# A change to a kernel

A Trainium2 kernel in raw Bass. Each change is traced through the code before it is run; then its result is given, and at the end why.

## The inputs

From the reference program:

~~~python
D_MODEL = 1024
BATCH = 1
SEQ = 256
DEPTH = 1
D_MIX = D_MODEL
N_GROUPS = 4
GROUP_W = D_MIX // N_GROUPS
A_HEADS = 4
A_QK_DIM = GROUP_W // A_HEADS // 2
A_V_DIM = 2 * A_QK_DIM
B_HEADS = 4
B_HEAD_DIM = GROUP_W // B_HEADS
MOBA_BLOCK = 256
MOBA_TOPK = 3
C_HEADS = 4
C_V_DIM = GROUP_W // C_HEADS
C_K_DIM = C_V_DIM // 2
GLA_RANK = 16
GLA_TAU = 16.0
GLA_CHUNK = 64
D_WIDTH = GROUP_W
D_BLOCKS = 4
D_BLOCK_DIM = D_WIDTH // D_BLOCKS
CONV_W = 4
LRU_C = 8.0
N_EXPERTS = 32
TOP_K = 4
D_FF = D_MODEL
SWIGLU_ALPHA = 1.702
SWIGLU_LIMIT = 7.0
MOE_BLOCK = 128
Q_BLOCK = 128
EPS = 1e-6
A_Q = A_HEADS * 2 * A_QK_DIM
A_K = A_HEADS * 2 * A_QK_DIM
A_V = A_HEADS * A_V_DIM
B_Q = GROUP_W
B_K = GROUP_W
B_V = GROUP_W
C_Q = C_HEADS * C_K_DIM
C_K = C_HEADS * C_K_DIM
C_V = C_HEADS * C_V_DIM
C_G = GLA_RANK
C_R = C_HEADS * C_V_DIM
D_X = D_WIDTH
D_G = D_WIDTH
D_IN = A_Q + A_K + A_V + B_Q + B_K + B_V + C_Q + C_K + C_V + C_G + C_R + D_X + D_G
DEPTH_2 = 2
SSD_EXPAND = 2
def setup_inputs(seed=0):
    out = dict(first_inputs(seed))
    for name, value in second_inputs(seed + 1).items():
        if name != "x":
            out[name + "_2"] = value
    return out
def setup_inputs(seed=0):
    import zlib
    import numpy as np
    out = dict(_drawn_inputs(seed))
    spreads = {}
    factors = {'a_q_gain': 4.051,
     'a_k_gain': 4.673,
     'a_lam_k1': 3.68,
     'a_lam_q2': 200.0,
     'a_out_gain': 3.04,
     'b_q_gain': 8.0,
     'b_k_gain': 8.0,
     'c_b_g': 3.78,
     'c_out_gain': 4.027,
     'd_conv_b': 2.675,
     'd_b_a': 30.257,
     'd_b_x': 8.0,
     'router_b': 2.974,
     'exp_b_up': 8.0,
     'exp_b_down': 8.0,
     'ffn1_post_g_2': 3.593,
     'mix_post_g_2': 2.726,
     'ssd_d_2': 4.616,
     'ssd_norm_g_2': 3.051,
     's5_lambda_re_2': 64.0,
     's5_lambda_im_2': 24.496,
     's5_b_re_2': 34.368,
     's5_b_im_2': 35.064,
     's5_c_re_2': 34.488,
     's5_c_im_2': 34.488,
     's5_log_step_2': 25.68,
     'ffn2_pre_g_2': 4.119,
     'ffn2_post_g_2': 16.505}
    for name, (base, spread) in spreads.items():
        noise = np.random.default_rng([zlib.crc32(name.encode()), seed]).standard_normal(out[name].shape)
        drawn = base * np.exp(spread * noise) if base else spread * noise
        out[name] = __import__('jax').numpy.asarray(drawn.astype(out[name].dtype))
    for name, factor in factors.items():
        out[name] = (out[name] * factor).astype(out[name].dtype)
    return out
~~~

## The kernel

This version passes the check below. Parts that the changes do not touch are left out, as marked.

~~~python
from contextlib import ExitStack
import concourse.bass as bass
from concourse import mybir
P = 128
D = 1024
TOK = 256
TT = TOK // P
KT = D // P
W = 256
SLOTS = 6
TILES12 = 12 // SLOTS
NE = 32
TOPK = 4
BT = 64
OVER = 16
# ... lines 16 to 19 left out
ESLOTS = 6
# ... lines 21 to 55 left out
def build(nc, a, out, upto=99):
    ctx = ExitStack()
    with ctx:
        def sb(name, shape, dt=F32):
            return ctx.enter_context(nc.sbuf_tensor(name, shape, dt))
        sems = {}
        def sem(name):
            if name not in sems:
                sems[name] = ctx.enter_context(nc.semaphore(name))
            return sems[name]
        ctx.enter_context(nc.allow_non_contiguous_dma(reason="small vectors and state matrices"))
        with nc.sbuf_tensor("ring_lower", [P, SLOTS, 2048], F32R) as ring_lower:
            pass
        ring = sb("ring", [P, SLOTS, 2048])
# ... lines 70 to 88 left out
        AW = 21568 + 12288
        with nc.sbuf_tensor("arena", [P, AW], F32) as arena:
            pass
        with ExitStack() as second:
            def alias(name, n, dt=F32):
                return second.enter_context(nc.sbuf_tensor(name, [P, n], dt))
            u_both = alias("u_both", 4096, F32R)
            ya_lower = alias("ya_lower", 4096, F32R)
# ... lines 97 to 102 stand in the diff
        w_upper = sb("w_upper", [P, 6144], F32R)
        y5_lower = sb("y5_lower", [P, 2048], F32R)
# ... lines 105 to 111 left out
        ps = ctx.enter_context(nc.psum_tensor("ps", [P, 8, 512], F32))
        def view(at, *shape, of=arena):
            n = 1
            for s in shape:
                n *= s
            assert at + n <= of.shape[1], (at, shape)
            v = of[:, at:at + n]
            if len(shape) == 2:
                v = v.rearrange("p (a b) -> p a b", b=shape[1])
            elif len(shape) == 3:
                v = v.rearrange("p (a b c) -> p a b c", b=shape[1], c=shape[2])
            return v
        def col(t, c):
            return t[:, c:c + 1]
        def bank(b, *shape):
            v = ps[:, b, :]
            n = 1
            for s in shape:
                n *= s
            v = v[:, 0:n]
            if len(shape) == 2:
                v = v.rearrange("p (a b) -> p a b", b=shape[1])
            elif len(shape) == 3:
                v = v.rearrange("p (a b c) -> p a b c", b=shape[1], c=shape[2])
            return v
        uT = view(0, KT, TOK)
        mean32 = view(33728, P)
        w_ready = [sem(f"w_ready{s}") for s in range(SLOTS)]
        w_used = sem("w_used")
        def load_tile(sp, T, rnd, src, by_rows=False):
# ... lines 142 to 144 left out
            sp.wait_ge(w_used, number + 1)
            sp.sem_inc(sem("slots_taken"), 1)
# ... lines 147 to 153 left out
        def load_slot(sp, T, rnd, src, width=None):
            s = T % SLOTS
            rounds = rnd + T // SLOTS
            sp.wait_ge(w_used, rounds * SLOTS + s + 1)
            sp.sem_inc(sem("slots_taken"), 1)
            dst = ring[:, s, :] if width is None else ring[:, s, :].rearrange("p (j n) -> p j n", n=width)
            sp.dma_start(dst, src).then_inc(w_ready[s], 16)
        EAT = 21440
        e_ready = [sem(f"e_ready{s}") for s in range(ESLOTS // 2)]
        e_used = sem("e_used")
        o_ready = [sem(f"o_ready{s}") for s in range(ESLOTS // 2)]
        FREE_SLOTS = 4
# ... lines 166 to 168 left out
        def each_pair(eng, body, first=0):
# ... lines 170 to 190 left out
        def eslot(k):
            return view(EAT + 2048 * k, 2048)
# ... lines 193 to 198 left out
        def skip_tile(sp, T, rnd):
            s = T % SLOTS
            sp.wait_ge(w_used, (rnd + T // SLOTS) * SLOTS + s + 1)
            sp.sem_inc(w_ready[s], 16)
        def landed(pe, T, rnd):
            pe.wait_ge(w_ready[T % SLOTS], (rnd + T // SLOTS + 1) * 16)
        def multiplied(eng, T, rnd):
            eng.wait_ge(w_used, (rnd + T // SLOTS + 1) * SLOTS + T % SLOTS + 1)
        def wcols(T):
            return ring[:, T % SLOTS, :].rearrange("p (k n) -> p k n", n=W)
        def wrows(T):
            return ring[:, T % SLOTS, :].rearrange("p (j n) -> p j n", n=D)
# ... lines 211 to 218 stand in the diff
        L_U5 = L_FFN1 + 3 * NCH
        L_Z = L_U5 + 4
# ... lines 221 to 244 left out
        c_col = small[:, 176:184]
        def sp_program(sp):
# ... lines 247 to 265 stand in the diff
                T += 1
            skip_tile(sp, T_MOE - 1, 0)
# ... lines 268 to 273 left out
            def up_loads(count, e, odd, first=False, ks=range(0, ESLOTS, 2)):
                for k in ks:
                    if count is None:
                        sp.wait_ge(w_used, (T_WOUT1 + 3) // SLOTS * SLOTS + SLOTS + (T_WOUT1 + 3) % SLOTS + 1)
                        if k == 4:
                            sp.wait_ge(sem("router_step"), 4)
                    else:
                        sp.wait_ge(e_used, count + k + 2 if first is False else ESLOTS)
                    sp.sem_inc(sem("slots_taken"), 1)
# ... lines 283 to 288 left out
            def late_loads(b, e, ks=range(0, SLOTS, 2)):
                for T in [T_MOE + k for k in ks]:
                    s = T % SLOTS
                    sp.wait_ge(w_used, (b + T // SLOTS) * SLOTS + s + 2)
                    sp.sem_inc(sem("slots_taken"), 1)
                    sp.sem_inc(w_ready[s + 1], 16)
                    dst = ring[:, s:s + 2, :]
                    if T == T_MOE:
                        sp.dma_start(dst, up_pairs(e)[ESLOTS // 2]).then_inc(w_ready[s], 16)
# ... lines 298 to 365 left out
        eps = small[:, 249:250]
        one = small[:, 250:251]
        zero = small[:, 253:254]
        def pre_norm_act(act):
# ... lines 370 to 373 left out
            nc.scalar.activation(ss[:, 2:4], ss[:, 0:2], ACT.Sqrt, bias=eps, scale=1.0 / D).then_inc(
# ... lines 375 to 391 left out
        def post_norm_act(act, half, p, done):
            bias, scale = (eps_half, 4.0 / D) if half else (eps, 1.0 / D)
# ... lines 394 to 397 left out
            nc.scalar.activation(ss[:, 2:3], ss[:, 0:1], ACT.Sqrt, bias=bias, scale=scale).then_inc(sem("branch_rms"), 1)
# ... lines 399 to 407 left out
            nc.scalar.activation(ss[:, 3:4], ss_rest, ACT.Sqrt, bias=ss_part, scale=scale).then_inc(
# ... lines 409 to 426 left out
        def rms_act(act, n):
            for t in range(TT):
# ... lines 429 to 434 left out
                nc.scalar.activation(ss[:, 2 + t:3 + t], ss[:, t:t + 1], ACT.Sqrt, bias=eps, scale=1.0 / D).then_inc(
# ... lines 436 to 463 left out
        def mix_u_act(act, n, gain, shift=None):
            for k in (2, 3, 6, 7):
                src = turned(act, n, k)
                nc.scalar.activation(uT[:, k, :], src, ACT.Identity, bias=shift(k) if shift else zero,
                                     scale=gain(k)).then_inc(sem("u_bank57"), 1)
        def mix_u_dve(dve, n, gain, shift=None):
            for k in (0, 1, 4, 5):
# ... lines 471 to 475 left out
                ins.then_inc(sem("u_bank46"), 1)
        def u_strip(pe, i, k):
            pe.wait_ge(sem("u_bank57" if k & 2 else "u_bank46"), i * 4 + k // 4 * 2 + k % 2 + 1)
        def feature_tile(pe, T, rnd, b, rhs, part=None, strip=None):
            landed(pe, T, rnd)
            w = wcols(T)
            for m in range(2):
                for k in range(KT):
                    if strip and m == 0:
                        strip(k)
                    ins = nc.tensor.matmul(bank(b, 2, TOK)[:, m, :], w[:, k, m * P:(m + 1) * P], rhs[:, k, :],
                                           start=(k == 0 and (part is None or (part == 0 and m == 0))),
                                           stop=(k == KT - 1 and part != 0),
                                           skip_group_check=part is not None)
            return ins.then_inc(w_used, 1)
        NSPLIT, NUPPER, NPARTS = 32, 10, 8
# ... lines 492 to 497 stand in the diff
                    return T + s - first
            return L_XBC + s
        def split_upper(act, li, s, rnd):
            T = tile_of(s)
            landed(act, T, rnd)
            if s > 1:
                multiplied(act, tile_of(s - 2), rnd)
# ... lines 505 to 515 stand in the diff
            for m in range(2):
                c = slice(m * P, m * P + P)
                for k in range(KT):
                    ins = passes_mm(bank(b, 2, TOK)[:, m, :], wh[:, k, c], wl[:, k, c], uh[:, k, :], ul[:, k, :],
                                    True, k == 0 and (part is None or (part == 0 and m == 0)),
                                    k == KT - 1 and part != 0, part is not None)
            ins.then_inc(w_used, 1)
        def split_token_tile(pe, li, s, outs, uh, ul, last, counts):
            wh, wl = split_weights(pe, li, s, W)
            for t, ks in ((0, range(6)), (1, range(6)), (0, (6, 7)), (1, (6, 7))) if counts else (
# ... lines 526 to 528 left out
                ts = slice(t * P, t * P + P)
# ... lines 530 to 534 left out
            ins.then_inc(w_used, 1)
        def token_tile(pe, T, rnd, outs, lhs):
            landed(pe, T, rnd)
            w = wcols(T)
            for t in range(TT):
                for k in range(KT):
                    ins = nc.tensor.matmul(outs[t], lhs[:, k, t * P:(t + 1) * P], w[:, k, :],
                                           start=(k == 0), stop=(k == KT - 1))
            return ins.then_inc(w_used, 1)
# ... lines 544 to 591 left out
        SQ = view(6144, 8, TOK)
# ... lines 593 to 690 left out
        def mod_act(act):
            act.wait_ge(sem("c_in"), 16)
# ... lines 693 to 709 stand in the diff
            multiplied(act, T + KT - 1, 0)
            for q in range(4):
                r = slice(32 * q, 32 * q + 1)
                ins = nc.scalar.activation(mod_rows[r, n, :], bank(b, 512)[r, :], ACT.Copy)
            ins.then_inc(sem("mod_rows"), 1)
# ... lines 715 to 726 left out
        def mod_pe(pe):
            pe.sem_inc(sem("tile_mm"), 1)
# ... lines 729 to 740 left out
        glow = view(20608, TOK)
        NF = len(WIN1_FEATURE)
# ... lines 743 to 756 left out
        RG = view(12800, 2, 2, TOK)
        clam = small[:, 92:98]
# ... lines 759 to 776 stand in the diff
                sem("gla_mm"), 1)
            for w in range(2):
# ... lines 779 to 781 left out
            ins.then_inc(sem("gla_mm"), 1)
            feature(pe, 3, 1)
            feature(pe, 4, 2)
# ... lines 785 to 787 left out
            ins.then_inc(sem("gla_mm"), 1)
# ... lines 789 to 794 left out
            ins.then_inc(sem("gla_mm"), 1)
# ... lines 796 to 802 left out
            pe.wait_ge(sem("qk_rms"), 2)
# ... lines 804 to 813 left out
            ins.then_inc(sem("gla_mm"), 1)
            token(pe, 2, 1)
        def gla_out_pe(pe):
            pe.wait_ge(sem("gla_step"), 4)
            pe.wait_ge(sem("act_gates"), 2)
            for hp in range(2):
# ... lines 820 to 825 left out
                for c in range(1, NCK):
                    cs = slice(64 * c, 64 * c + 64)
                    ins = nc.tensor.matmul(o[:, cs],
                                           SBD[:, c - 1, 2 * hp:2 * hp + 2, :].rearrange("p h e -> p (h e)"),
# ... lines 830 to 836 stand in the diff
                ins = nc.tensor.matmul(bank(7, 2, TOK)[:, t, :], mean64[:], OG2[:, t, :], start=True, stop=True)
# ... lines 838 to 843 stand in the diff
                v.tensor_scalar(DX_c[:, t, :], bank(2, 2, TOK)[:, t, :], col(vec1, cw + 6 + t),
                                col(vec1, V1["d_conv_b"] + t), ALU.mult, ALU.add)
            for lag in (1, 2, 3):
                dve.drain()
                for t in range(2):
                    v.scalar_tensor_tensor(
                        out=DX_c[:, t, lag:], in0=bank(2, 2, TOK)[:, t, 0:TOK - lag],
                        scalar=col(vec1, cw + 2 * (3 - lag) + t), in1=DX_c[:, t, lag:], op0=ALU.mult, op1=ALU.add)
            multiplied(dve, T_WIN1 + 1, 0)
# ... lines 853 to 858 stand in the diff
            lam_dve(dve)
            v.tensor_scalar(clam[:, 4:6], lamc, 0.0, None, ALU.min)
            v.memset(attS, 0.0)
            dve.wait_ge(sem("lru_outputs"), 1)
            dve.drain()
            v.tensor_tensor(clam[:, 4:6], clam[:, 4:6], clam[:, 2:4], ALU.subtract)
# ... lines 865 to 885 stand in the diff
        def gla_out_dve(dve):
            dve.wait_ge(sem("gla_mm"), 6)
            for j in range(2):
                ins = nc.vector.tensor_copy(OG[:, j, :], bank((4, 7)[j], TOK))
            ins.then_inc(sem("heads_out_raw"), 1)
        def v_token(dve, n, b, j):
# ... lines 892 to 897 stand in the diff
            nc.scalar.activation(clam[:, 2:4], clam[:, 0:2], ACT.Exp, scale=-1.0)
            act.drain()
            nc.scalar.activation(clam[:, 2:4], clam[:, 2:4], ACT.Ln, bias=one).then_inc(sem("lru_outputs"), 1)
            def squares(n):
# ... lines 902 to 908 stand in the diff
            nc.scalar.activation(E[:, 1, :], E[:, 1, :], ACT.Exp, scale=-1.0)
            act.drain()
            nc.scalar.activation(E[:, 1, :], E[:, 1, :], ACT.Ln, bias=one).then_inc(sem("decay_exps"), 1)
            act.wait_ge(sem("gla_mm"), 2)
            for w, b in enumerate(("d_b_a", "d_b_x")):
                for t in range(2):
                    ins = nc.scalar.activation(RG[:, w, t, :], bank(5 + w, 2, TOK)[:, t, :], ACT.Sigmoid,
# ... lines 916 to 939 stand in the diff
            act.wait_ge(sem("heads_out_mean"), 1)
            nc.scalar.activation(OG2, bank(7, 2, TOK), ACT.Sqrt, bias=eps).then_inc(sem("heads_out_rms"), 1)
# ... lines 942 to 946 left out
        def qk_norm_pe(pe):
            pe.wait_ge(sem("qk_squares"), 4)
            for t in range(8):
                ins = nc.tensor.matmul(bank(t // 2, 2, TOK)[:, t % 2, :], mean32 if t < 4 else mean64[:],
                                       SQ[:, t, :], start=True, stop=True)
            ins.then_inc(sem("qk_mean"), 1)
        def lam_dve(dve):
            dve.wait_ge(sem("small1_in"), SMALL1_IN)
            nc.vector.tensor_tensor(lamv[:, 0, :], lamv[:, 0, :], lamv[:, 1, :], ALU.mult)
            nc.vector.tensor_tensor(lamv[:, 2, :], lamv[:, 2, :], lamv[:, 3, :], ALU.mult)
            dve.drain()
# ... lines 958 to 966 stand in the diff
                                                     in1=SQ[:, t, :], op0=ALU.mult, op1=ALU.mult)
            ins.then_inc(sem("qk_ready"), 1)
            nc.vector.tensor_tensor(lam[:, 3:4], lam[:, 1:2], lam[:, 0:1], ALU.subtract)
# ... lines 970 to 973 left out
        def attention_pe(pe):
# ... lines 975 to 989 left out
            for r in range(3):
                if r == 1:
# ... lines 992 to 998 stand in the diff
                    scores(2)
                elif r == 2:
# ... lines 1001 to 1027 left out
        def attention_dve(dve):
            def read(r):
# ... lines 1030 to 1042 left out
                scale = (32 if r < 2 else 64) ** -0.5
                nc.vector.tensor_scalar(nmx_of[r % 2], mx, -scale, None, ALU.mult).then_inc(sem("row_max"), 1)
# ... lines 1045 to 1087 left out
        def attention_act(act):
            for r in range(3):
                S, nmx, sums = S_of[r % 2], nmx_of[r % 2], sums_of[r % 2]
                act.wait_ge(sem("row_max"), r + 1)
                scale = (32 if r < 2 else 64) ** -0.5
                for q, c in ((0, slice(0, P)), (1, slice(P, 384))):
                    for i in range(4):
                        j = 4 * q + i
                        ins = nc.scalar.activation(S[:, i, c], S[:, i, c], ACT.Exp, bias=nmx[:, j:j + 1],
                                                   scale=scale, accum_out=sums[:, j:j + 1])
                ins.then_inc(sem("exps"), 1)
# ... lines 1099 to 1105 stand in the diff
            nc.scalar.activation(QK[:, 4:6, :], bank(3, 2, TOK), ACT.Sqrt, bias=eps).then_inc(sem("heads_out_rms"), 1)
        def gla_decays_dve(dve):
            dve.wait_ge(sem("decay_exps"), 1)
            nc.vector.scalar_tensor_tensor(out=G, in0=G, scalar=0.0, in1=E[:, 1, :], op0=ALU.min,
                                           op1=ALU.subtract)
# ... lines 1111 to 1133 left out
            dve.wait_ge(sem("gla_mm"), 3)
            nc.vector.tensor_copy(KDT, bank(7, 2, P)).then_inc(sem("gla_step"), 1)
            dve.wait_ge(sem("gla_mm"), 4)
# ... lines 1137 to 1143 left out
            dve.wait_ge(sem("gla_mm"), 5)
# ... lines 1145 to 1176 left out
        def lru_scan_dve(dve):
            dve.wait_ge(sem("lru_outputs"), 4)
            nc.vector.tensor_tensor(RG[:, 1, :, :], RG[:, 1, :, :], OC2, ALU.mult)
            dve.drain()
            for t in range(2):
# ... lines 1182 to 1187 stand in the diff
            for ks in (range(2, KT), range(2)):
                if ks[0] == 0:
# ... lines 1190 to 1193 left out
                for t in range(TT):
                    for k in ks:
                        ins = nc.tensor.matmul(bank(2 * t, 2, W)[:, 0, :], yT[:, k, t * P:(t + 1) * P], w[:, k, :],
                                               start=(k == 2), stop=(k == 1), skip_group_check=True)
            ins.then_inc(w_used, 1)
            for n in range(1, 4):
# ... lines 1200 to 1207 left out
                ins.then_inc(w_used, 1)
            landed(pe, T_MOE - 1, 0)
            multiplied(pe, T_MOE - 2, 0)
            pe.sem_inc(w_used, 1)
# ... lines 1212 to 1270 left out
        def router_act(act):
            act.wait_ge(sem("router_step"), 1)
            nc.scalar.activation(R[:, 0, :, :], R[:, 0, :, :], ACT.Exp).then_inc(sem("h_rows"), 1)
# ... lines 1274 to 1279 left out
        def router_dve(dve):
# ... lines 1281 to 1305 left out
            nc.vector.tensor_tensor(R[:, 0, :, :], L, m8[:, :, 0:1].to_broadcast([P, TT, NE]),
                                    ALU.subtract).then_inc(sem("router_step"), 1)
# ... lines 1308 to 1404 left out
        def overflow_dve(dve):
# ... lines 1406 to 1442 left out
            nc.vector.tensor_scalar(of[:, 2, :], of[:, 2, :], float(BT), None, ALU.mult).then_inc(sem("blocks"), 1)
# ... lines 1444 to 1453 left out
        def passes_mm(out_, wh, wl, xh, xl, w_is_lhs, start, stop, skip):
            for n, (w_, x_) in enumerate(((wh, xh), (wh, xl), (wl, xh))):
                ins = nc.tensor.matmul(out_, w_ if w_is_lhs else x_, x_ if w_is_lhs else w_,
                                       start=start and n == 0, stop=stop and n == 2, skip_group_check=skip)
            return ins
# ... lines 1459 to 1473 left out
        of = view(7684, 5, OVER)
# ... lines 1475 to 1488 left out
        def experts_pe(pe):
# ... lines 1490 to 1529 left out
            def up(b, at, half, turn, keep):
                pos, odd, loads = at
# ... lines 1532 to 1535 left out
                for k in range(KT):
                    T = T_MOE + k - ESLOTS
                    if turn == 0:
                        if k >= ESLOTS:
                            landed(pe, T - T % 2, pos)
# ... lines 1541 to 1547 stand in the diff
                        ins = up_slice(ring[:, T % SLOTS, :], k, half)
                    if not keep:
                        ins.then_inc(e_used if k < ESLOTS else w_used, 1)
# ... lines 1551 to 1567 left out
            def down(b, at, turn, keep):
                pos = at[0]
                pe.wait_ge(sem("hidden_t"), b + 1)
                for c in range(4):
# ... lines 1572 to 1575 left out
                    if not keep:
                        ins.then_inc(w_used, 1)
# ... lines 1578 to 1630 left out
            pe.sem_inc(sem("xe_moved"), 1)
# ... lines 1632 to 1646 left out
        def experts_act(act):
            def copy_picked(count, dst, b=B_PICK):
                act.wait_ge(sem("picked"), count)
                nc.scalar.activation(dst, bank(b, HALF), ACT.Copy).then_inc(sem("picked_read"), 1)
            def sigmoid(b, dst=X_sig):
                act.wait_ge(sem("expert_gate"), b + 1)
                nc.scalar.activation(dst, X_gate, ACT.Sigmoid, scale=1.702).then_inc(sem("expert_sigmoid"), 1)
            def hidden_copy(b, at):
                act.wait_ge(sem("hidden_turned"), b + 1)
                nc.scalar.activation(hidden_t.rearrange("p c h n -> p (c h n)"), bank(at, HALF), ACT.Copy).then_inc(
                    sem("hidden_t"), 1)
            def scat_copy(b):
                act.wait_ge(sem("put_mm"), b + 1)
                nc.scalar.activation(scat, bank(B_TURN, TOK), ACT.Copy).then_inc(sem("scat_ready"), 1)
            def y_copy():
                nc.scalar.activation(y_sb, bank(B_PICK, HALF), ACT.Copy).then_inc(sem("y_copied"), 1)
            def block(b, pos, first_y, picks, dst, moved=False):
# ... lines 1664 to 1670 left out
                if moved:
                    nc.scalar.activation(xe_low, xe_next, ACT.Copy).then_inc(sem("xe_moved"), 1)
# ... lines 1673 to 1693 left out
        def experts_dve(dve):
# ... lines 1695 to 1703 left out
            dve.sem_inc(sem("sel_g_turned"), 1)
# ... lines 1705 to 1713 left out
            def block(b, pos, kept, chosen_next, second=False):
# ... lines 1715 to 1734 left out
                if kept is not None:
                    dve.sem_inc(sem("bias_ready"), 1)
# ... lines 1737 to 1853 left out
        WH = [w_upper[:, 2048 * k:2048 * k + 2048] for k in range(3)]
        WL = [w_lower[:, 2048 * k:2048 * k + 2048] for k in range(3)]
# ... lines 1856 to 1859 left out
        def ffn_up_pe(pe, T, T0, rnd, b, strip=None):
            multiplied(pe, T, rnd)
            k3 = (T - T0) % 3
            wh, wl = (w[k3].rearrange("p (k n) -> p k n", n=W) for w in (WH, WL))
# ... lines 1864 to 1885 left out
        def ffn_down_pe(pe, T, T0, rnd, count, par, last):
# ... lines 1887 to 1889 left out
            wh, wl = (w[k3].rearrange("p (j n) -> p j n", n=D) for w in (WH, WL))
            def half(j, t, hs_=(0, 1)):
                ts = slice(t * P, t * P + P)
# ... lines 1893 to 1915 left out
        def ffn_pe(pe, T0, r, nf):
            def strip(k):
# ... lines 1918 to 1940 left out
        def ffn_act(act, T0, r, nf, n, gain, extra=None):
# ... lines 1942 to 1958 left out
            def chunk(c, c4, rnd, last):
                first = 3 * c + 2
# ... lines 1961 to 1976 left out
        def ffn_dve(dve, T0, r, nf, n, gain, extra=None):
# ... lines 1978 to 1995 left out
            def chunk(c, c4, rnd, last):
                first, par = 3 * c + 2, c4 % 2
# ... lines 1998 to 2014 left out
        def u5_pe(pe, li, r):
            def strip(k):
# ... lines 2017 to 2141 left out
        def s5_turned(act, li, i, dst):
            for k in range(4):
                act.wait_ge(sem("s5_turned"), li * 13 + 4 * i + k + 1)
                ins = nc.scalar.activation(dst[k // 2][:, 4 * (k % 2):4 * (k % 2) + 4, :], bank(4 + k, 4, P), ACT.Copy,
                                           scale=-1.0 if i == 0 and k >= 2 else 1.0)
# ... lines 2147 to 2423 left out
        def proj_act(act, li, r):
# ... lines 2425 to 2431 left out
            nc.scalar.activation(YH, y5, ACT.Copy).then_inc(sem("mix_upper"), 1)
# ... lines 2433 to 2438 left out
            for n in range(12):
                multiplied(act, L_XBC + n, r)
                split_upper(act, li, S_XBC + n + 2, r)
                for t in range(2):
                    f = 2 * n + t
                    ins = nc.scalar.activation(xbc[:, f, :], bank(xbc_bank(n), 2, TOK)[:, t, :], ACT.Identity,
                                               bias=col(vec2, cb_ + f), scale=col(vec2, cw + 72 + f))
                ins.then_inc(sem("xbc_first"), 1)
                if n == 1:
                    act.wait_ge(sem("dt_mm"), li * 2 + 1)
                    nc.scalar.activation(dt_cols, bank(4, TOK), ACT.Copy).then_inc(sem("dt_act"), 1)
# ... lines 2450 to 2454 left out
                if n == 6:
                    act.drain()
                    nc.scalar.activation(ab, ab, ACT.Ln, bias=one).then_inc(sem("dt_act"), 1)
# ... lines 2458 to 2462 left out
                if n == 8:
                    act.wait_ge(sem("acum_mm"), li + 1)
                    nc.scalar.activation(sum_parts[:], bank(4, TOK), ACT.Copy).then_inc(sem("sum_upper"), 1)
# ... lines 2466 to 2470 left out
        def proj_dve(dve, li, r):
            cw = V2["conv_w"]
            lower_parts(dve, li, 1, XUL, uT, XUH).then_inc(sem("mix_parts"), 1)
# ... lines 2474 to 2499 left out
            def running_sums():
# ... lines 2501 to 2508 left out
                nc.vector.tensor_tensor(sum_parts[96:128], sum_rest[96:128], sum_parts[96:128].bitcast(F32),
                                        ALU.subtract).then_inc(sem("dt_sums"), 1)
# ... lines 2511 to 2538 left out
        rms = [view(26688 + TOK * g, TOK) for g in range(3)] + [view(3584, TOK)]
        def ssd_pe(pe, li, r):
            pe.wait_ge(sem("xbc_silu"), li * 12 + 12)
            def mean(g):
# ... lines 2543 to 2546 left out
                if g:
                    pe.wait_ge(sem("ya_rms"), li * 4 + g)
# ... lines 2549 to 2605 left out
        def ssd_dve(dve, li, r):
            v = nc.vector
            dt = dts[:, 0]
            def out_of(u):
# ... lines 2610 to 2613 left out
                                           in1=bank(2, 2, TOK)[:, i, :], op0=ALU.mult, op1=ALU.add)
                dve.drain()
                v.tensor_tensor(z[:, 2 * u:2 * u + 2, :], z[:, 2 * u:2 * u + 2, :],
# ... lines 2617 to 2624 stand in the diff
                ins.then_inc(sem("ya_ready"), 1)
                dve.drain()
            def add_squares(g):
# ... lines 2628 to 2688 left out
            split_lower(dve, li, S_WOUT + 2)
            split_lower(dve, li, S_WOUT + 3)
            multiplied(dve, L_WOUT + 2, r)
            ffn_first_lower(dve, L_FFN2, li * 2 + 1)
        def ssd_act(act, li, r):
            def square(u):
                act.wait_ge(sem("ya_part"), li * 8 + u + 1)
                f = slice(2 * u, 2 * u + 2)
# ... lines 2697 to 2703 stand in the diff
                nc.scalar.activation(AH[:, h, :], z[:, h, :], ACT.Copy).then_inc(sem("mix_upper"), 1)
            split_upper(act, li, S_GLU + 2, r)
            for u in range(8):
                if 0 < u < 5:
                    split_upper(act, li, S_GLU + 3 + u, r)
                elif u > 5:
                    split_upper(act, li, S_BA + u - 6, r)
# ... lines 2711 to 2720 left out
                nc.scalar.activation(M, M, ACT.Exp, scale=-1.0).then_inc(sem("decayed"), 1)
# ... lines 2722 to 2737 left out
            def merged_upper(n):
                act.wait_ge(sem("merged"), li * 4 + n + 1)
                t = slice(2 * n, 2 * n + 2)
                nc.scalar.activation(CH[:, t, :], ga[:, t, :], ACT.Copy).then_inc(sem("mix_upper"), 1)
# ... lines 2742 to 2858 left out
        def _(pe):
# ... lines 2860 to 2868 left out
            if upto >= 3:
                for li in range(LAYERS):
# ... lines 2871 to 2881 left out
                    for n in range(NPAD):
                        landed(pe, L_PAD + n, r)
                        multiplied(pe, L_PAD + n - 1, r)
                        pe.sem_inc(w_used, 1)
# ... lines 2886 to 2899 left out
~~~

## The check

Each version is built for the chip and then run in the instruction-level simulator with its race detector on. The run must end, and the outputs must be finite and agree with the reference within bounds. A version can fail by a data race, a semaphore race, a deadlock, NaN or inf, wrong values, a read of memory that it has not written, or a refusal by the build. The simulator fills memory that was never written with NaN and refuses most reads of bytes that still belong to an earlier tile.

## Change 1, to the kernel above

~~~diff
--- before.py
+++ after.py
@@ -97,6 +97,9 @@
             ya_upper = alias("ya_upper", 4096, F32R)
             alias("second_12288", 2048)
             merged_lower = alias("merged_lower", 2048, F32R)
+        with ExitStack() as third:
+            third.enter_context(nc.sbuf_tensor("third_0", [P, 21440], F32))
+            front = third.enter_context(nc.sbuf_tensor("front", [P, 8192], F32R))
         sb("arena_0", [P, 2048])
         u_upper = sb("u_upper", [P, 2048], F32R)
         sb("arena_4096", [P, 8192])
@@ -211,8 +214,7 @@
         T_ADA = 0
         T_WIN1 = 8
         T_ADA2 = T_WIN1 + len(WIN1_FEATURE) + len(WIN1_TOKEN)
-        EARLY = 4
-        T_WOUT1 = T_ADA2 + 16 - EARLY
+        T_WOUT1 = T_ADA2 + 16 + 2
         T_MOE = T_WOUT1 + 5
         T_L = T_MOE + 6 * NE
         L_FFN1 = T_L
@@ -247,19 +249,18 @@
             sp.sem_inc(w_used, SLOTS)
             sp.dma_start(c_col, a["c"].rearrange("a (k p) -> p (a k)", p=P)).then_inc(sem("c_in"), 16)
             sp.dma_start(x[:], a["x"].rearrange("a (t p) d -> p (a t) d", p=P)).then_inc(sem("x_in"), 16)
-            def ada_rows(T, c0, first=0):
-                for k in range(first, KT):
-                    load_slot(sp, T + k - first, 0, a["ada_w"][0, k * P:(k + 1) * P, c0:c0 + 2048])
+            def ada_rows(T, c0):
+                for k in range(KT):
+                    load_slot(sp, T + k, 0, a["ada_w"][0, k * P:(k + 1) * P, c0:c0 + 2048])
             ada_rows(T_ADA, 0)
             T = T_WIN1
             for n, c0 in enumerate(WIN1_FEATURE + WIN1_TOKEN):
                 load_tile(sp, T, 0, a["w_in"][0, :, c0:c0 + W])
                 T += 1
-                if n == 5:
-                    for k in range(EARLY):
-                        sp.dma_start(eslot(k), a["ada_w"][0, k * P:(k + 1) * P, 2048:4096]).then_inc(e_ready[k // 2], 16)
-            ada_rows(T_ADA2, 2048, EARLY)
-            ada_rows(T_ADA2 + KT - EARLY, 4096)
+            ada_rows(T_ADA2, 2048)
+            ada_rows(T_ADA2 + KT, 4096)
+            for T in (T_WOUT1 - 2, T_WOUT1 - 1):
+                skip_tile(sp, T, 0)
             T = T_WOUT1
             for n in range(4):
                 load_tile(sp, T, 0, a["w_out"][0, :, n * W:(n + 1) * W])
@@ -492,6 +493,23 @@
         BA_ORDER = ((0, 0), (1, 0), (0, 1), (1, 1), (2, 0), (2, 1), (3, 0), (3, 1))
         S_XBC, S_GLU, S_BA, S_WOUT = 0, 12, 20, 28
         MWH = [w_lower[:, 0:2048], w_lower[:, 2048:4096]]
+        NFRONT = 10
+        FH_W = [front[:, 0:2048], front[:, 2048:4096]]
+        FUH, FUL = view(4096, KT, TOK, of=front), view(6144, KT, TOK, of=front)
+        def front_upper(act, f):
+            T = T_WIN1 + 1 + f
+            landed(act, T, 0)
+            if f > 1:
+                multiplied(act, T - 2, 0)
+            nc.scalar.activation(FH_W[f % 2], ring[:, T % SLOTS, :], ACT.Copy).then_inc(sem("split_upper"), 1)
+        def front_lower(dve, f):
+            slot = (T_WIN1 + 1 + f) % SLOTS
+            dve.wait_ge(sem("split_upper"), f + 1)
+            nc.vector.tensor_tensor(ring_lower[:, slot, :], ring[:, slot, :], FH_W[f % 2].bitcast(F32),
+                                    ALU.subtract).then_inc(sem("split_lower"), 1)
+        def front_weights(pe, f):
+            pe.wait_ge(sem("split_lower"), f + 1)
+            return (w.rearrange("p (k n) -> p k n", n=W) for w in (FH_W[f % 2], ring_lower[:, (T_WIN1 + 1 + f) % SLOTS, :]))
         def tile_of(s):
             for first, T in ((S_WOUT, L_WOUT), (S_BA, L_BA), (S_GLU, L_GLU)):
                 if s >= first:
@@ -505,11 +523,11 @@
             nc.scalar.activation(MWH[s % 2], ring[:, T % SLOTS, :], ACT.Copy).then_inc(sem("split_upper"), 1)
         def split_lower(dve, li, s):
             slot = tile_of(s) % SLOTS
-            dve.wait_ge(sem("split_upper"), li * NSPLIT + s + 1)
+            dve.wait_ge(sem("split_upper"), NFRONT + li * NSPLIT + s + 1)
             nc.vector.tensor_tensor(ring_lower[:, slot, :], ring[:, slot, :], MWH[s % 2].bitcast(F32),
                                     ALU.subtract).then_inc(sem("split_lower"), 1)
         def split_weights(pe, li, s, n):
-            pe.wait_ge(sem("split_lower"), li * NSPLIT + s + 1)
+            pe.wait_ge(sem("split_lower"), NFRONT + li * NSPLIT + s + 1)
             return (w.rearrange("p (k n) -> p k n", n=n) for w in (MWH[s % 2], ring_lower[:, tile_of(s) % SLOTS, :]))
         def split_feature_tile(pe, li, s, b, uh, ul, part=None):
             wh, wl = split_weights(pe, li, s, W)
@@ -693,17 +711,13 @@
             nc.scalar.activation(small[:, 8:16], c_col, ACT.Silu).then_inc(
                 sem("cond_ready"), 1)
         def mod_slice(pe, T, b, k):
-            if T is None:
-                pe.wait_ge(e_ready[k // 2], 32)
-                w = eslot(k)
-            else:
-                landed(pe, T, 0)
-                w = ring[:, T % SLOTS, :]
+            landed(pe, T, 0)
+            w = ring[:, T % SLOTS, :]
             for q in range(4):
                 ins = nc.tensor.matmul(bank(b, 512)[32 * q:32 * q + 1, :], small[:, 8 + k:9 + k],
                                        w[:, 512 * q:512 * q + 512], start=(k == 0), stop=(k == KT - 1),
                                        skip_group_check=True)
-            ins.then_inc(e_used if T is None else w_used, 1)
+            ins.then_inc(w_used, 1)
         def mod_rows_copy(act, n, b, T):
             if n == 0:
                 act.wait_ge(sem("zeroed"), 1)
@@ -759,18 +773,30 @@
         def chunks(v):
             return v.rearrange("p (c t) -> p c t", t=64)
         lamc = vec1[:, V1["d_lambda"]:V1["d_lambda"] + 2]
-        def feature(pe, n, b, strip=None):
-            feature_tile(pe, T_WIN1 + n, 0, b, uT, strip=strip)
+        def feature(pe, n, b):
+            wh, wl = front_weights(pe, n - 1)
+            for m in range(2):
+                c = slice(m * P, m * P + P)
+                for k in range(KT):
+                    ins = passes_mm(bank(b, 2, TOK)[:, m, :], wh[:, k, c], wl[:, k, c], FUH[:, k, :], FUL[:, k, :],
+                                    True, k == 0, k == KT - 1, False)
+            ins.then_inc(w_used, 1)
         def token(pe, n, b):
-            token_tile(pe, T_WIN1 + NF + n, 0, [bank(b, 2, W)[:, t, :] for t in range(TT)], uT)
+            wh, wl = front_weights(pe, NF - 1 + n)
+            for t in range(TT):
+                ts = slice(t * P, t * P + P)
+                for k in range(KT):
+                    ins = passes_mm(bank(b, 2, W)[:, t, :], wh[:, k, :], wl[:, k, :], FUH[:, k, ts], FUL[:, k, ts],
+                                    False, k == 0, k == KT - 1, False)
+            ins.then_inc(w_used, 1)
         def win1_pe(pe):
-            feature(pe, 0, 2, lambda k: u_strip(pe, 0, k))
-            feature(pe, 1, 4)
+            feature_tile(pe, T_WIN1, 0, 2, uT, strip=lambda k: u_strip(pe, 0, k))
             pe.wait_ge(sem("small1_in"), SMALL1_IN)
             for k in range(KT):
                 ins = nc.tensor.matmul(bank(3, TOK)[0:16, :], wcg[:, k, :], uT[:, k, :],
                                        start=(k == 0), stop=(k == KT - 1))
             ins.then_inc(sem("glow_mm"), 1)
+            feature(pe, 1, 4)
             feature(pe, 2, 0)
             pe.wait_ge(sem("glow"), 1)
             nc.tensor.matmul(bank(4, TOK), wg2[0:16, :], glow[0:16, :], start=True, stop=True).then_inc(
@@ -830,7 +856,7 @@
                                            QE[:, 0, cs], start=False, stop=(c == NCK - 1), skip_group_check=True)
             ins.then_inc(sem("gla_mm"), 1)
             pe.wait_ge(sem("gla_mm"), 6)
-            pe.sem_inc(e_used, ESLOTS - FREE_SLOTS)
+            pe.sem_inc(e_used, ESLOTS)
         def gla_mean_pe(pe):
             pe.wait_ge(sem("heads_out_squares"), 1)
             for t in range(2):
@@ -838,6 +864,10 @@
             ins.then_inc(sem("heads_out_mean"), 1)
         def win1_dve(dve):
             v = nc.vector
+            dve.wait_ge(sem("split_upper"), 1)
+            v.tensor_tensor(FUL, uT, FUH.bitcast(F32), ALU.subtract)
+            front_lower(dve, 0)
+            front_lower(dve, 1)
             multiplied(dve, T_WIN1, 0)
             cw = V1["d_conv_w"]
             for t in range(2):
@@ -853,6 +883,7 @@
             v.tensor_copy(C_in, bank(4, 2, TOK))
             dve.wait_ge(sem("glow_mm"), 1)
             v.tensor_copy(glow[0:16, :], bank(3, TOK)[0:16, :]).then_inc(sem("glow"), 1)
+            front_lower(dve, 2)
             def qk(n):
                 multiplied(dve, T_WIN1 + 2 + n, 0)
                 v.tensor_copy(QK[:, 2 * n:2 * n + 2, :], bank(n, 2, TOK)).then_inc(sem("qk_raw"), 1)
@@ -865,21 +896,28 @@
             dve.drain()
             v.tensor_scalar(clam[:, 4:6], clam[:, 4:6], 8.0, None, ALU.mult)
             qk(0)
+            front_lower(dve, 3)
             dve.wait_ge(sem("gla_mm"), 1)
             v.tensor_scalar(G, bank(4, TOK), col1["c_b_g"], None, ALU.add).then_inc(sem("decays"), 1)
             gla_decays_dve(dve)
             qk(1)
+            front_lower(dve, 4)
             lru_gates_dve(dve)
             gla_factors_dve(dve)
             qk(2)
+            front_lower(dve, 5)
             lru_inputs_dve(dve)
             gla_inner_dve(dve)
             qk(3)
+            front_lower(dve, 6)
             lru_scan_dve(dve)
+            front_lower(dve, 7)
             qk_norm_dve(dve)
+            front_lower(dve, 8)
             dve.wait_ge(sem("act_gates"), 1)
             v.tensor_tensor(yT[:, 6:8, :], RG[:, 0, :, :], DG_g, ALU.mult)
             v_token(dve, 0, 7, 2)
+            front_lower(dve, 9)
             gla_states_dve(dve)
             v_token(dve, 1, 0, 0)
             v_token(dve, 2, 1, 1)
@@ -892,6 +930,11 @@
             multiplied(dve, T_WIN1 + NF + n, 0)
             nc.vector.tensor_copy(V_tok[:, j, :, :], bank(b, 2, W)).then_inc(sem("v_tok"), 1)
         def win1_act(act):
+            act.drain()
+            act.wait_ge(sem("u_bank46"), 4)
+            nc.scalar.activation(FUH, uT, ACT.Copy)
+            front_upper(act, 0)
+            front_upper(act, 1)
             act.wait_ge(sem("vec_copied"), 1)
             nc.scalar.activation(clam[:, 0:2], lamc, ACT.Abs)
             act.drain()
@@ -902,7 +945,9 @@
                 act.wait_ge(sem("qk_raw"), n + 1)
                 nc.scalar.activation(SQ[:, 2 * n:2 * n + 2, :], QK[:, 2 * n:2 * n + 2, :], ACT.Square).then_inc(
                     sem("qk_squares"), 1)
+            front_upper(act, 2)
             squares(0)
+            front_upper(act, 3)
             act.wait_ge(sem("decays"), 1)
             nc.scalar.activation(E[:, 1, :], G, ACT.Abs)
             act.drain()
@@ -916,24 +961,31 @@
                                                bias=col(vec1, V1[b] + t))
             ins.then_inc(sem("lru_outputs"), 1)
             squares(1)
+            front_upper(act, 4)
             act.wait_ge(sem("decays"), 2)
             nc.scalar.activation(E, E, ACT.Exp).then_inc(sem("decay_exps"), 1)
             act.wait_ge(sem("lam_sums"), 1)
             nc.scalar.activation(lam[:, 0:2], lam[:, 0:2], ACT.Exp).then_inc(sem("qk_rms"), 1)
+            front_upper(act, 5)
             act.wait_ge(sem("lru_inputs"), 1)
             nc.scalar.activation(OC2, RG[:, 0, :, :], ACT.Tanh, scale=-1.0)
             nc.scalar.activation(OC, RG[:, 0, :, :], ACT.Exp).then_inc(sem("lru_outputs"), 1)
             squares(2)
             act.wait_ge(sem("lru_inputs"), 2)
             nc.scalar.activation(OC2, OC2, ACT.Sqrt).then_inc(sem("lru_outputs"), 1)
+            front_upper(act, 6)
             squares(3)
+            front_upper(act, 7)
             multiplied(act, T_WIN1 + 6, 0)
             nc.scalar.activation(DG_g, bank(5, 2, TOK), ACT.Gelu_apprx_tanh).then_inc(sem("act_gates"), 1)
             act.wait_ge(sem("qk_mean"), 1)
             nc.scalar.activation(SQ.rearrange("p a b -> p (a b)"), ps[:, 0:4, :].rearrange("p a b -> p (a b)"),
-                                 ACT.Sqrt, bias=eps).then_inc(sem("qk_rms"), 1)
-            multiplied(act, T_WIN1 + 7, 0)
+                                 ACT.Ln, bias=eps).then_inc(sem("qk_rms"), 1)
+            act.drain()
+            nc.scalar.activation(SQ, SQ, ACT.Exp, scale=-0.5).then_inc(sem("qk_rms"), 1)
+            front_upper(act, 8)
             nc.scalar.activation(CR_s, bank(4, 2, TOK), ACT.Silu).then_inc(sem("act_gates"), 1)
+            front_upper(act, 9)
         def gla_norm_act(act):
             act.wait_ge(sem("heads_out_raw"), 1)
             nc.scalar.activation(OG2, OG, ACT.Square).then_inc(sem("heads_out_squares"), 1)
@@ -958,9 +1010,7 @@
             nc.vector.tensor_reduce(lam[:, 0:1], lamv[:, 0, :], AX, ALU.add)
             nc.vector.tensor_reduce(lam[:, 1:2], lamv[:, 2, :], AX, ALU.add).then_inc(sem("lam_sums"), 1)
         def qk_norm_dve(dve):
-            dve.wait_ge(sem("qk_rms"), 2)
-            nc.vector.reciprocal(SQ, SQ)
-            dve.drain()
+            dve.wait_ge(sem("qk_rms"), 3)
             for n, g in enumerate(("a_q_gain", "a_k_gain", "b_q_gain", "b_k_gain")):
                 t = slice(2 * n, 2 * n + 2)
                 ins = nc.vector.scalar_tensor_tensor(out=QK[:, t, :], in0=QK[:, t, :], scalar=col1[g],
@@ -992,7 +1042,7 @@
                     pe.wait_ge(sem("heads_out_rms"), 1)
                 for n, ks in SLICES_OF[r]:
                     for k in ks:
-                        mod_slice(pe, None if n == 0 and k < EARLY else T_ADA2 - EARLY + KT * n + k, 6 + n, k)
+                        mod_slice(pe, T_ADA2 + KT * n + k, 6 + n, k)
                 if r == 0:
                     gla_mean_pe(pe)
                     pe.wait_ge(sem("scores_read"), 2)
@@ -1099,7 +1149,7 @@
                 if r == 0:
                     gla_norm_act(act)
                 else:
-                    mod_rows_copy(act, r, 5 + r, T_ADA2 - EARLY + KT * (r - 1))
+                    mod_rows_copy(act, r, 5 + r, T_ADA2 + KT * (r - 1))
             act.wait_ge(sem("heads_out_raw"), 2)
             nc.scalar.activation(QK[:, 2:4, :], QK[:, 0:2, :], ACT.Square).then_inc(sem("heads_out_squares"), 1)
             act.wait_ge(sem("heads_out_mean"), 2)
@@ -1182,6 +1232,9 @@
                 nc.vector.tensor_tensor_scan(RG[:, 0, t, :], OC[:, t, :], RG[:, 1, t, :], 0.0, ALU.mult, ALU.add)
             dve.drain()
         def wout1_pe(pe):
+            for T in (T_WOUT1 - 2, T_WOUT1 - 1):
+                landed(pe, T, 0)
+                pe.sem_inc(w_used, 1)
             landed(pe, T_WOUT1, 0)
             w = wcols(T_WOUT1)
             pe.wait_ge(sem("yt1_ready"), 1)
@@ -1541,7 +1594,7 @@
                         elif odd:
                             pe.wait_ge(o_ready[k // 2], loads * (32 if k >= 4 else 16))
                         else:
-                            pe.wait_ge(e_ready[k // 2], loads * 16 + (32 if k < EARLY else 0))
+                            pe.wait_ge(e_ready[k // 2], loads * 16)
                     if k < ESLOTS:
                         ins = up_slice(oslot(k) if odd else eslot(k), k, half)
                     else:
@@ -2617,8 +2670,6 @@
                                 xbc[:, 2 * u:2 * u + 2, :], ALU.mult).then_inc(sem("ya_part"), 1)
             def scale(g):
                 dve.wait_ge(sem("ya_rms"), li * 4 + g + 1)
-                v.reciprocal(rms[g], rms[g])
-                dve.drain()
                 for f in range(4 * g, 4 * g + 4):
                     ins = v.scalar_tensor_tensor(out=z[:, f, :], in0=z[:, f, :], scalar=col(vec2, V2["norm_g"] + f),
                                                  in1=rms[g], op0=ALU.mult, op1=ALU.mult)
@@ -2697,7 +2748,9 @@
                 nc.scalar.activation(xbc[:, f, :], z[:, f, :], ACT.Square).then_inc(sem("ya_squares"), 1)
             def root(g):
                 act.wait_ge(sem("ya_mean"), li * 4 + g + 1)
-                nc.scalar.activation(rms[g], bank(3, TOK), ACT.Sqrt, bias=eps).then_inc(sem("ya_rms"), 1)
+                nc.scalar.activation(rms[g], bank(3, TOK), ACT.Ln, bias=eps)
+                act.drain()
+                nc.scalar.activation(rms[g], rms[g], ACT.Exp, scale=-0.5).then_inc(sem("ya_rms"), 1)
             def upper(g):
                 act.wait_ge(sem("ya_ready"), li * 4 + g + 1)
                 h = slice(4 * g, 4 * g + 4)
~~~

### Trace

1. Hunks in order.
   - `front` (8192 F32R columns) is aliased behind `third_0` (21440 columns).
   - `EARLY` is gone; `T_WOUT1 = T_ADA2 + 16 + 2`.
   - SP loads all 16 ada tiles through the ring and skips two tiles.
   - New `front_upper`, `front_lower` and `front_weights`; the later `split_*` waits gain `NFRONT`.
   - `mod_slice` uses only the ring and `w_used`.
   - `feature` and `token` become three-pass products; the glow product moves before feature 1.
   - `e_used` gets `ESLOTS` at once.
   - DVE and ACT gain ten lower and ten upper calls. Sqrt plus reciprocal becomes Ln plus Exp for qk and for `rms`.
   - The mod indices shift, PE counts two skipped tiles, and the `e_ready` target loses 32.

2. Space and addresses. `third_0` puts `front` at column 21440 of the arena, ending at 29632, below AW = 33856, so nothing grows. This is exactly `eslot(0)` to `eslot(3)`. `FH_W` takes 0..4095, `FUH` 4096..6143 and `FUL` 6144..8191, so `view`'s assertion holds at 8192. Does anything else live there during win1? The old code sent DMAs there from the sixth win1 load, gated by tile 7 being used, and kept the data until attention. The printed temporaries (`SQ` 6144, `RG` 12800, `glow` 20608..20863) lie outside it. `rms` at 26688 is used only in the later SSD. The remaining temporaries of lines 743-756 are left out.

3. Tile numbers. `NFRONT = 10` agrees with 11 win1 tiles, 8..18, if NF = 8. Then T_ADA2 = 19, T_WOUT1 goes from 31 to 37 and T_MOE from 36 to 42. The shift is 6, one full ring round, so slot numbers stay the same and every `T // SLOTS` grows by one. Ada tiles are 19..34, skips 35 and 36, w_out 37..40, old skip 41. `up_loads` with count None waits for w_used 36+6+4+1 = 47, which is tile 40 used. This agrees.

4. The split of u. ACT drains, waits `u_bank46` 4, and copies `uT` to `FUH`. ACT's own strips are covered by the drain, DVE's by the wait. DVE waits `split_upper` 1, which is incremented by a later ACT instruction after the FUH copy on a strict FIFO engine. Its own uT writes are ordered through ACT's wait on `u_bank46`. PE reads `FUH` and `FUL` only after `split_lower` 1, whose instruction follows the FUL subtraction. Each new name has a writer first.

5. The weight buffers. Upper f=0 and f=1 land tiles 9 and 10 and write the two halves. Upper f=2 lands tile 11 and waits for tile 9 multiplied: w_used 16. At f=9, tile 18 waits for tile 16, w_used 23. PE's tile f-2 itself waited for lower f-2, so DVE has also finished reading that half. The lower part is written in place into the ring slot, and SP refills it only after `w_used`. The DVE read of the ring is ordered behind ACT's `landed`. Both buffers are closed.

6. Is there a cycle among PE, ACT and DVE?
   - First trips: PE runs tile 8, glow and feature 1 (lower 0), then feature 2 (lower 1). DVE needs tiles 8 and 9 and glow, then lower 2; ACT's upper 2 needs only tile 9. PE waits glow, which DVE emits before lower 2. No cycle.
   - Middle: DVE does qk(0), then lower 3; ACT does squares(0), then upper 3, needing tile 10. Decays need gla_mm 1, issued before feature 3. qk(1) needs feature 3, which has lower 2. Lower 4 needs upper 4 after squares(1), satisfied by qk(1). Factors need ACT's second Exp, whose decays 2 came from `gla_decays_dve`. Upper 5 needs tile 12, which is feature 4 with lower 3.
   - Last: qk(3) needs feature 5 with lower 4. Lower 6 precedes the scan, lower 7 precedes qk_norm. Lower 8 needs upper 8, which waits for tile 15, feature 7 with lower 6. Lower 9 needs tile 16, token 0 with lower 7. Token 2 takes lower 9, before `gla_states_dve`.
   The positions of features 5..7 and tokens 0..1 on PE are in omitted lines. A cycle would arise, for one, with feature 7 before the products DVE needs in `gla_inner_dve`; nothing printed shows that.

7. The removed `multiplied(act, T_WIN1 + 7, 0)` guarded `CR_s`'s read of bank 4. `front_upper(act, 8)` has T = 17 and executes `multiplied(act, T - 2, 0)`, the same tile 15. That line replaces it.

8. PSUM order. Bank 4 is now written by feature 1 after the glow product in bank 3. DVE still copies `C_in` before `glow`, and PE waits glow before overwriting bank 4. Feature 4 into bank 2 comes after that wait too, behind the conv reads. The three-pass groups use start only at k=0 of pass 0. The second half's start clears bits of a finished first half, whose data remain, as the Trainium skill's PSUM page states.

9. `qk_rms`. Lam gives 1, Ln gives 2, Exp gives 3. PE's wait for 2 still means banks 0..3 have been read; DVE waits 3. ACT drains between Ln and Exp. exp(-0.5 ln(m+eps)) is the reciprocal root, so removing both reciprocals is right, including `rms[g]`, which `scale` reads after `ya_rms`. Is Ln's operand positive? A mean of squares plus eps is.

10. The two PE skips. `landed(pe, T, 0)` then `pe.sem_inc(w_used, 1)` lack the `multiplied` of the T_MOE-1 skip. The PSUM page warns that a sequencer increment can pass a matmul in flight, so could it count before tile 34's matmul? ACT's `mod_rows_copy(act, 2, ...)` waits for tile 34 (w_used 41). Only afterwards does ACT emit `heads_out_squares` 2, and PE's second mean needs that. If that mean stands in the omitted tail of attention, PE knows tile 34 completed before `wout1_pe`. The placement is not printed, so this closes only conditionally. SP's side is sound: skip 35 waits w_used 36 (tile 29) and skip 36 waits 37 (tile 30) before touching `w_ready`.

11. Expert counts. e_used was 4 + 2 = 6 and is now 6 in one increment, after `pe.wait_ge(sem("gla_mm"), 6)`, behind all front products. `e_ready[0..1]` formerly held 32 from two early loads each; those are gone, and so is the +32. Later splits add NFRONT = 10 on both wait sides.

12. Weighing. No certain fault appears. The weakest points are the skip increments without their own completion wait and the unseen PE order. The riskiest new access is ACT's rewrite of `FH_W[f % 2]`, closed by `multiplied(act, T - 2, 0)`. A pass is forecast; a semaphore race at the skips would be the likeliest failure.

Verdict before the run: it passes the check (chance of passing: 77 in 100).

### Result

The version passed the check. It also gave the right result on a Trainium2 chip.

## Why change 1 passed

A near version failed with a data race:

~~~text
PsumBankConflict: PSUM bank conflict (core 0): PE WRITE(ps) and the earlier DVE READ(ps) both use PSUM bank 4, partitions 0-31, and nothing orders them: the earlier instruction is DVE instruction #41 and engine PE is only synchronized with DVE instructions through #40.
Prior Instruction I-4627 : DVE TensorCopy wait:S[w_used]>=16 out=[dt.float32@arena_set+8192:[[33856, 128], [1, 512]]] in=[dt.float32@ps_set+2048:[[4096, 128], [1, 512]]] 
[cut]
~~~

From that version to this one:

~~~diff
--- before.py
+++ after.py
@@ -880,8 +880,8 @@
                         out=DX_c[:, t, lag:], in0=bank(2, 2, TOK)[:, t, 0:TOK - lag],
                         scalar=col(vec1, cw + 2 * (3 - lag) + t), in1=DX_c[:, t, lag:], op0=ALU.mult, op1=ALU.add)
+            multiplied(dve, T_WIN1 + 1, 0)
+            v.tensor_copy(C_in, bank(4, 2, TOK))
             dve.wait_ge(sem("glow_mm"), 1)
             v.tensor_copy(glow[0:16, :], bank(3, TOK)[0:16, :]).then_inc(sem("glow"), 1)
-            multiplied(dve, T_WIN1 + 1, 0)
-            v.tensor_copy(C_in, bank(4, 2, TOK))
             front_lower(dve, 2)
             def qk(n):
~~~

The easiest place to break is PSUM bank 4. PE writes it in `feature(pe, 1, 4)`, DVE copies it out with `v.tensor_copy(C_in, bank(4, 2, TOK))`, and PE then overwrites it with `nc.tensor.matmul(bank(4, TOK), wg2[0:16, :], ...)`. The only printed wait before that overwrite which follows the DVE copy is `pe.wait_ge(sem("glow"), 1)`. DVE raises `glow` on the copy out of bank 3, so it covers only DVE work up to that copy. Here the `C_in` copy stands before it and is covered.

In the near version `glow` was raised first and the `C_in` copy came next. The message fits: the DVE read waits for `w_used` 16, which is tile 9 multiplied, reads 512 columns of bank 4, and is #41, while PE is synchronized only through #40. The PE instruction is cut from the message; the overwrite after `glow` is the likely one. The `w_used` wait orders the read after feature 1, not before the next write.

The rule is in the message and, as a semaphore guard by bank and quadrant, in the Trainium skill's PSUM page. The weight halves hold through `multiplied(act, T - 2, 0)`, and `FUL` through the wait for `split_upper` 1. The near version on a chip: not run.

The trace in hindsight. The forecast was right. Step 8 decided it: it names bank 4, "DVE still copies `C_in` before `glow`" and PE's wait for `glow`, which is the order the near version lacked. Step 12 ranked the `FH_W` rewrite as riskiest instead.

Step 6 is false in "ACT's upper 2 needs only tile 9": `front_upper(act, 2)` also needs tile 11 landed, through `landed(act, T, 0)`. No cycle follows, since tile 11 loads once tile 5 is used (`w_used` 12).

Steps 2, 6 and 10 rested on left-out lines. The pass settles, for the checker, the omitted temporaries, PE order and skip counts; the correct chip run shows no harm there but proves no order.

To carry over. When products are reordered across PSUM banks, check for each bank's next PE write that the semaphore it waits on is raised at or after the last read of that bank, not by an earlier instruction on the reading engine, nor by a sequencer increment that follows the read with no wait or drain covering it.
